# Two-layer decoder trunk with gated feed-forward blocks, windowed attention and retention

A Trainium2 kernel in Tile, and a series of changes to it. Each change is traced through the code, then its result is given.

The kernel runs two layers of feed-forward, mixer (windowed attention plus retention) and feed-forward over 512 tokens, each followed by a scaled residual and a layer norm. Weights are loaded by DMA into two `raw` slots and split into a high and a low unit (six slots per tag in the `unit` pool), and `mm3` adds three TensorE products per operand pair into PSUM. In feed-forward blocks 2 to 10, seven half-size products with sums of weight and activation quarters replace eight. `Weights.pump` loads and splits ahead of use, limited by `LOOK` and `UBUFS`, while `step` interleaves generator tasks such as `attention`, `retention` and `y_to_xT` with the projections. Semaphores are generated from the traced reads and writes, and a tile's slot is released after all its accessors.

## The inputs

The reference program's inputs, by name, type and shape:

~~~text
x: float32 [1, 512, 1024]
w_in: float32 [2, 1024, 2816]
w_out: float32 [2, 1024, 1024]
attn_sinks: float32 [2, 8]
ffn1_w_gu: float32 [2, 1024, 5632]
ffn1_w_down: float32 [2, 2816, 1024]
ffn2_w_gu: float32 [2, 1024, 5632]
ffn2_w_down: float32 [2, 2816, 1024]
ln1_g: float32 [2, 1024]
ln1_b: float32 [2, 1024]
ln2_g: float32 [2, 1024]
ln2_b: float32 [2, 1024]
ln3_g: float32 [2, 1024]
ln3_b: float32 [2, 1024]
~~~

## The kernel

This version passes the check below.

~~~python
import math
from contextlib import ExitStack
import concourse.bass as bass
from concourse import mybir
from concourse.masks import make_identity
F32 = mybir.dt.float32
F32R = mybir.dt.float32r
AF = mybir.ActivationFunctionType
ALU = mybir.AluOpType
AX = mybir.AxisListType
PSUM = bass.MemoryType.PSUM
DEPTH = 2
SEQ = 512
D = 1024
DFF = 2816
P = 128
KC = D // P
NFP = DFF // 256
NF = DFF // P
NT = SEQ // P
HD = 64
ALPHA = (2 * DEPTH) ** 0.25
LN_EPS = 1e-5
GN_EPS = 1e-6
SCALE = HD ** -0.5
TAIL = 4
SEVEN = (2, 3, 4, 5, 6, 7, 8, 9, 10)
UBUFS = 6
LOOK = 6
DELAY = (4, 3, 9, 9)
QA, KA, VA, QR, KR, VR, GR = 0, 512, 640, 768, 1280, 1792, 2304
NOSYNC = mybir.DependencyInfo(mybir.DependencyClass.NoSync, mybir.DependencyReason.DATA)
class Weights:
    def __init__(self, T, items):
        self.T, self.items = T, items
        self.emitted = self.taken = self.out = 0
        self.ready = []
        self.raws, self.nraw = {}, 0
    def pump(self):
        while self.emitted < len(self.items) and self.emitted < self.taken + LOOK:
            raw, load, pool, cut = self.items[self.emitted]
            if pool is None and self.out >= UBUFS:
                return
            self.load(raw, load)
            if pool is None:
                self.out += 1
                hi, lo = self.T.units()
            else:
                hi, lo = pool()
            self.ready.append(cut(self.raws[raw], hi, lo))
            self.emitted += 1
            for r2, l2, _, _ in self.items[self.emitted :]:
                if r2 != raw:
                    self.load(r2, l2)
                    break
    def load(self, raw, fn):
        if raw not in self.raws:
            self.raws[raw] = fn()
    def take(self):
        self.out += 1
        return self.T.units()
    def get(self):
        self.pump()
        self.taken += 1
        return self.ready.pop(0)
    def done(self, n=1):
        self.out -= n
        self.pump()
class Trunk:
    def __init__(self, tc, ctx):
        self.tc, self.nc = tc, tc.nc
        self.n = 0
        self.now = 0
        self.pin = True
        self.tasks = []
        self.later = []
        nc = self.nc
        self.base = ctx.enter_context(tc.tile_pool(name="base", bufs=1))
        self.rawp = ctx.enter_context(tc.tile_pool(name="rawp", bufs=2))
        self.unit = ctx.enter_context(tc.tile_pool(name="unit", bufs=UBUFS))
        self.small = ctx.enter_context(tc.tile_pool(name="small", bufs=4))
        self.psum = ctx.enter_context(tc.tile_pool(name="psum", bufs=8, space=PSUM))
        self.ident = self.base.tile([P, P], F32, name="ident")
        make_identity(nc, self.ident)
        self.mhalf = self.base.tile([P, 8], F32, name="mhalf")
        nc.vector.memset(self.mhalf, -0.5)
        self.xh = self.base.tile([P, KC, SEQ], F32R, name="xh")
        self.xl = self.base.tile([P, KC, SEQ], F32R, name="xl")
        self.Y = self.base.tile([P, NT, D], F32, name="Y")
    def spawn(self, gen, delay=0):
        task = [self.now + delay, gen]
        self.tasks.append(task)
        return task
    def run(self, task):
        w = next(task[1], None)
        if w is None:
            self.tasks.remove(task)
            return False
        task[0] = self.now + w
        return True
    def step(self):
        self.now += 1
        for task in list(self.tasks):
            while task in self.tasks and task[0] <= self.now:
                self.run(task)
    def finish(self, tasks):
        for task in tasks:
            while task in self.tasks:
                self.run(task)
    def nm(self, s):
        self.n += 1
        return f"{s}_{self.n}"
    def ps(self):
        return self.psum.tile([P, 512], F32, tag="ps", name=self.nm("ps"))
    def raw(self):
        return self.rawp.tile([P, 2048], F32, tag="raw", name=self.nm("raw"))
    def units(self, pool=None, tag="u", bufs=None):
        pool = pool or self.unit
        kw = {} if bufs is None else {"bufs": bufs}
        hi = pool.tile([P, 1024], F32R, tag=tag + "h", name=self.nm("uh"), **kw)
        lo = pool.tile([P, 1024], F32R, tag=tag + "l", name=self.nm("ul"), **kw)
        return hi, lo
    def split(self, hi, lo, src):
        a = self.nc.scalar.copy(hi, src)
        b = self.nc.vector.tensor_sub(lo, src, hi.bitcast(F32))
        if self.pin:
            self.tc.keep_in_program_order(a)
            self.tc.keep_in_program_order(b)
    def mm3(self, out, a, b, start, stop):
        (ah, al), (bh, bl) = a, b
        mm = self.nc.tensor.matmul
        mm(out, ah, bh, start=start, stop=False)
        mm(out, ah, bl, start=False, stop=False)
        mm(out, al, bh, start=False, stop=stop)
    def chain(self, ins, prev):
        if prev is not None:
            self.tc.add_manual_dep(ins.ins, prev.ins.name, NOSYNC, reason="bank order")
        return ins
    def cols_item(self, w, c0, key):
        def load():
            v = self.raw().rearrange("p (k c) -> p k c", k=KC)
            src = w[:, c0 : c0 + 256].rearrange("(k p) c -> p k c", p=P)
            if self.later is not None:
                self.later.append(lambda: self.nc.sync.dma_start(v[:, :, P:], src[:, :, P:]))
                self.nc.sync.dma_start(v[:, :, :P], src[:, :, :P])
            else:
                self.nc.sync.dma_start(v, src)
            return v
        def cut(c):
            def go(v, hi, lo):
                hv, lv = (t.rearrange("p (k c) -> p k c", k=KC) for t in (hi, lo))
                self.split(hv, lv, v[:, :, c * P : (c + 1) * P])
                return hv, lv
            return go
        return [(key, load, None, cut(c)) for c in range(2)]
    def pair_item(self, w, c0, key):
        load = self.cols_item(w, c0, key)[0][1]
        def cut(c):
            def go(v, hi, lo):
                r = v[:, :, c * P : (c + 1) * P].rearrange("p k (h i e) -> p k h i e", h=2, e=2)
                h5, l5 = (t.rearrange("p (k h e i) -> p k h e i", k=KC, h=2, e=2) for t in (hi, lo))
                for e in range(2):
                    self.split(h5[:, :, :, e, :], l5[:, :, :, e, :], r[:, :, :, :, e])
                return [t.rearrange("p (k c) -> p k c", k=KC) for t in (hi, lo)]
            return go
        return [(key, load, None, cut(c)) for c in range(2)]
    def heads_item(self, w, cp, key):
        def load():
            v = self.raw().rearrange("p (k v e) -> p k v e", k=KC, v=2)
            for kv in range(2):
                c0 = QA + kv * 256 + cp * P
                self.nc.sync.dma_start(v[:, :, kv, :], w[:, c0 : c0 + P].rearrange("(k p) c -> p k c", p=P))
            return v
        def cut(c):
            def go(v, hi, lo):
                h4, l4 = (t.rearrange("p (k v e) -> p k v e", k=KC, v=2) for t in (hi, lo))
                self.split(h4, l4, v[:, :, :, c * HD : (c + 1) * HD])
                return [t.rearrange("p (k c) -> p k c", k=KC) for t in (hi, lo)]
            return go
        return [(key, load, None, cut(c)) for c in range(2)]
    def wide_item(self, w, c0, kh, key):
        def load():
            v = self.raw().rearrange("p (k c) -> p k c", k=4)
            self.nc.sync.dma_start(v, w[kh * 512 : (kh + 1) * 512, c0 : c0 + 512].rearrange("(k p) c -> p k c", p=P))
            return v
        def cut(j):
            def go(v, hi, lo):
                hv, lv = (t.rearrange("p (k c) -> p k c", k=2) for t in (hi, lo))
                self.split(hv, lv, v[:, 2 * j : 2 * j + 2, :])
                return hv, lv
            return go
        return [(key, load, None, cut(j)) for j in range(2)]
    def rows_item(self, w, r0, key, pools, heads=False):
        def load():
            v = self.raw().rearrange("p (c n) -> p c n", c=2)
            if heads:
                for kv in range(2):
                    q0 = kv * 256 + r0 // 2
                    self.nc.sync.dma_start(v[kv * HD : (kv + 1) * HD],
                                           w[q0 : q0 + P, :].rearrange("(c p) n -> p c n", p=HD))
            else:
                self.nc.sync.dma_start(v, w[r0 : r0 + 256, :].rearrange("(c p) n -> p c n", p=P))
            return v
        def cut(c):
            def go(v, hi, lo):
                self.split(hi, lo, v[:, c, :])
                return hi, lo
            return go
        return [(key, load, pools[c], cut(c)) for c in range(2)]
    def seven_items(self, a, u):
        sums = {}
        def blocks(v):
            h = KC // 2
            return v[:, :h, :P], v[:, h:, :P], v[:, :h, P:], v[:, h:, P:]
        def wide(t):
            return t.rearrange("p (k c) -> p k c", k=KC)
        def first(v, hi, lo):
            hv, lv = wide(hi), wide(lo)
            self.split(hv, lv, v[:, :, :P])
            return hv, lv
        def s12(q):
            def go(v, hi, lo):
                s = sums[q] = self.gpool.tile([P, 4, KC // 2, P], F32, tag="S", name=self.nm("S"), bufs=2)
                a11, a12, a21, a22 = blocks(v)
                self.nc.vector.tensor_add(s[:, 0], a21, a22)
                self.nc.vector.tensor_sub(s[:, 1], s[:, 0], a11)
                hv, lv = wide(hi), wide(lo)
                self.split(hv, lv, s[:, 0:2].rearrange("p s k c -> p (s k) c"))
                return hv, lv
            return go
        def s34(q):
            def go(v, hi, lo):
                s = sums[q]
                a11, a12, a21, a22 = blocks(v)
                self.nc.vector.tensor_sub(s[:, 2], a11, a21)
                self.nc.vector.tensor_sub(s[:, 3], a12, s[:, 1])
                hv, lv = wide(hi), wide(lo)
                self.split(hv, lv, s[:, 2:4].rearrange("p s k c -> p (s k) c"))
                return hv, lv
            return go
        def last(v, hi, lo):
            hv, lv = wide(hi), wide(lo)
            for i, r in enumerate((self.W.raws[a[0][0]], v)):
                ks = slice(i * (KC // 2), (i + 1) * (KC // 2))
                self.split(hv[:, ks], lv[:, ks], blocks(r)[3])
            return hv, lv
        (ka, la, _, _), (ku, lu, _, _) = a[0], u[0]
        return [(ka, la, None, first), (ka, la, None, s12(0)), (ka, la, None, s34(0)), (ku, lu, None, last),
                (ku, lu, None, first), (ku, lu, None, s12(1)), (ku, lu, None, s34(1))]
    def ffn_items(self, gu, down, key):
        items = []
        for fp in range(NFP):
            a = self.cols_item(gu, fp * 256, (key, "a", fp))
            u = self.cols_item(gu, DFF + fp * 256, (key, "u", fp))
            if fp == 0:
                items += [a[0], u[0], a[1], u[1]]
            else:
                items += self.seven_items(a, u) if fp in SEVEN else a + u
        for fp in range(NFP):
            late = [self.tail_units if fp * 2 + c >= NF - TAIL else None for c in range(2)]
            items += self.rows_item(down, fp * 256, (key, "d", fp), late)
        return items
    def mix_items(self, w_in, w_out, key):
        items = self.cols_item(w_in, KA, (key, "kv"))
        for cp in range(2):
            items += self.heads_item(w_in, cp, (key, "q", cp))
        for kh in range(2):
            items += self.wide_item(w_in, VR, kh, (key, "vr", kh))
        for pp in range(2):
            k = self.pair_item(w_in, KR + pp * 256, (key, "kr", pp))
            q = self.pair_item(w_in, QR + pp * 256, (key, "qr", pp))
            items += k + q
        for kh in range(2):
            items += self.wide_item(w_in, GR, kh, (key, "gr", kh))
        for j in range(4):
            items += self.rows_item(w_out, j * 256, (key, "o", j), [self.out_units if j < 2 else None] * 2, j < 2)
        return items
    def proj(self, out, u, t0, t1):
        hv, lv = u
        for k in range(KC):
            self.mm3(out, (hv[:, k, :], lv[:, k, :]),
                     (self.xh[:, k, t0:t1], self.xl[:, k, t0:t1]), k == 0, k == KC - 1)
            if k == KC - 1 or (k == KC // 2 - 1 and t1 - t0 == SEQ):
                yield
    def projs(self, *args):
        for _ in self.proj(*args):
            self.step()
    def proj_tok(self, out, us, t):
        ts = slice(t * P, (t + 1) * P)
        for k in range(KC):
            hv, lv = us[k // 2]
            self.mm3(out, (self.xh[:, k, ts], self.xl[:, k, ts]), (hv[:, k % 2, :], lv[:, k % 2, :]),
                     k == 0, k == KC - 1)
            if k % 4 == 3:
                self.step()
    def to_xT(self, src, t, c0, dst=None):
        nc = self.nc
        xh, xl = dst or (self.xh, self.xl)
        b = self.ps()
        for c in range(4):
            nc.tensor.transpose(b[:, c * P : (c + 1) * P], src[:, c * P : (c + 1) * P], self.ident)
        bv = b.rearrange("p (c t) -> p c t", c=4)
        ts = slice(t * P, (t + 1) * P)
        self.split(xh[:, c0 : c0 + 4, ts], xl[:, c0 : c0 + 4, ts], bv)
    def y_to_xT(self, t):
        self.to_xT(self.Y[:, t, :512], t, 0)
        self.to_xT(self.Y[:, t, 512:], t, 4)
        yield 0
    def load_ln(self, pool, g, b, tag="ln"):
        gb = pool.tile([P, 2, D], F32, tag=tag, name=self.nm("ln"))
        self.nc.sync.dma_start(gb[:, 0, :], g.partition_broadcast(P))
        self.nc.sync.dma_start(gb[:, 1, :], b.partition_broadcast(P))
        return gb[:, 0, :], gb[:, 1, :]
    def norm(self, t, halves, gb, out=None, delay=4):
        nc = self.nc
        g, b = gb
        y = self.Y[:, t, :]
        st = self.small.tile([P, 2, 6], F32, tag="st", name=self.nm("st"))
        for h in range(2):
            hs = slice(h * 512, (h + 1) * 512)
            nc.vector.scalar_tensor_tensor(out=y[:, hs], in0=y[:, hs], scalar=ALPHA, in1=halves[h],
                                           op0=ALU.mult, op1=ALU.add)
            nc.vector.bn_stats(out=st[:, h, :], in_=y[:, hs])
        mv = self.small.tile([P, 2], F32, tag="mv", name=self.nm("mv"))
        nc.vector.bn_aggr(out=mv, in_=st)
        ve = self.small.tile([P, 1], F32, tag="ve", name=self.nm("ve"))
        nc.vector.tensor_scalar_add(ve, mv[:, 1:2], LN_EPS)
        rs = self.small.tile([P, 1], F32, tag="rs", name=self.nm("rs"))
        nc.gpsimd.tensor_tensor(out=rs, in0=ve, in1=self.mhalf[:, 0:1], op=ALU.pow)
        nc.vector.scalar_tensor_tensor(out=y, in0=y, scalar=mv[:, 0:1], in1=g, op0=ALU.subtract, op1=ALU.mult)
        parts = [slice(0, D)] if out is None else [slice(0, 512), slice(512, D)]
        for hs in parts:
            nc.vector.scalar_tensor_tensor(out=y[:, hs], in0=y[:, hs], scalar=rs, in1=b[:, hs],
                                           op0=ALU.mult, op1=ALU.add)
            if out is not None:
                nc.sync.dma_start(out[t * P : (t + 1) * P, hs], y[:, hs])
        if out is None:
            self.pend.append(self.spawn(self.y_to_xT(t), delay))
    def tail_units(self):
        return self.units(self.fpool, "tl", TAIL)
    def ffn(self, g, b, out=None):
        nc, tc, W = self.nc, self.tc, self.W
        with ExitStack() as ctx:
            hpool = ctx.enter_context(tc.tile_pool(name=self.nm("ffnh"), bufs=1))
            gctx = ExitStack()
            gp = self.gpool = gctx.enter_context(tc.tile_pool(name=self.nm("ffng"), bufs=1))
            hT = hpool.tile([P, NF, SEQ], F32, name=self.nm("hT"))
            H = KC // 2
            Th = gp.tile([P, 4, H, 256], F32R, name=self.nm("Th"))
            Tl = gp.tile([P, 4, H, 256], F32R, name=self.nm("Tl"))
            def sums_of_x():
                x = hT[:, NF - KC :, :]
                B = [[x[:, i * H : (i + 1) * H, j * 256 : (j + 1) * 256] for j in range(2)] for i in range(2)]
                for i in range(2):
                    ks = slice(i * H, (i + 1) * H)
                    for j in range(2):
                        ts = slice(j * 256, (j + 1) * 256)
                        nc.vector.tensor_add(B[i][j], self.xh[:, ks, ts].bitcast(F32), self.xl[:, ks, ts].bitcast(F32))
                        yield 1
                for i, (dst, p_, q_) in enumerate(((B[0][0], B[0][1], B[0][0]), (B[0][1], B[1][1], B[0][1]),
                                                   (B[1][1], B[1][1], B[0][0]), (B[1][0], B[1][0], B[1][1]))):
                    nc.vector.tensor_sub(dst, p_, q_)
                    self.split(Th[:, i], Tl[:, i], dst)
                    yield 1
            def product(out, u, ui, b):
                for k in range(H):
                    self.mm3(out, (u[0][:, ui * H + k, :], u[1][:, ui * H + k, :]),
                             (b[0][:, k, :], b[1][:, k, :]), k == 0, k == H - 1)
            def xb(i, j):
                return [v[:, i * H : (i + 1) * H, j * 256 : (j + 1) * 256] for v in (self.xh, self.xl)]
            def tb(i):
                return Th[:, i], Tl[:, i]
            T1, T3, T2, T4 = (tb(i) for i in range(4))
            def seven(u0, getu, q, u22):
                w, x, y, z = (self.ps() for _ in range(4))
                lo, hi = slice(0, 256), slice(256, 512)
                C = gp.tile([P, 5, 256], F32, tag="C", name=self.nm("C"), bufs=2)
                p1 = gp.tile([P, 256], F32, tag="p1", name=self.nm("p1"), bufs=2)
                t = gp.tile([P, 512], F32, tag="t2", name=self.nm("t2"), bufs=2)
                two = lambda v: v.rearrange("p (b c) -> p b c", b=2)
                product(w[:, lo], u0, 0, xb(0, 0))
                nc.scalar.copy(p1, w[:, lo])
                product(x[:, hi], u0, 1, xb(1, 0))
                W.done()
                self.step()
                us = getu()
                product(y[:, lo], us, 0, T1)
                product(x[:, lo], us, 1, T2)
                W.done()
                self.step()
                nc.vector.tensor_add(C[:, 0:2], p1[:, None, :].to_broadcast([P, 2, 256]), two(x))
                us = getu()
                product(y[:, hi], us, 0, T3)
                nc.vector.tensor_add(two(t), C[:, 0:1, :].to_broadcast([P, 2, 256]), two(y))
                product(z[:, lo], us, 1, xb(1, 1))
                W.done()
                self.step()
                nc.vector.tensor_add(C[:, 4], t[:, hi], y[:, lo])
                u22 = u22 or getu()
                product(z[:, hi], u22, q, T4)
                self.step()
                nc.vector.tensor_add(C[:, 2:4], two(t), two(z))
                return C[:, 1:5].rearrange("p b c -> p (b c)"), u22
            def glu7(fp):
                a, u22 = seven(W.get(), W.get, 0, None)
                nc.scalar.activation(a, a, AF.Silu)
                u, _ = seven(W.get(), W.get, 1, u22)
                W.done()
                nc.vector.scalar_tensor_tensor(out=hT[:, 2 * fp : 2 * fp + 2, :].rearrange("p f t -> p (f t)"), in0=u,
                                               scalar=0.5, in1=a, op0=ALU.mult, op1=ALU.mult)
            def gate(f, a, u, t0, t1):
                sa = gp.tile([P, 512], F32, tag="t2", name=self.nm("t2"), bufs=2)
                nc.scalar.activation(sa[:, : t1 - t0], a[:, : t1 - t0], AF.Silu)
                nc.vector.scalar_tensor_tensor(out=hT[:, f, t0:t1], in0=u[:, : t1 - t0], scalar=0.5,
                                               in1=sa[:, : t1 - t0], op0=ALU.mult, op1=ALU.mult)
            def glu(au, f, t0, t1):
                a, u = self.ps(), self.ps()
                self.projs(a[:, : t1 - t0], au[0], t0, t1)
                self.projs(u[:, : t1 - t0], au[1], t0, t1)
                gate(f, a, u, t0, t1)
            for fp in range(NFP):
                if fp == 0:
                    us = [W.get() for _ in range(6)]
                    self.pin = False
                    au = [us[0:2], us[2:4]]
                    self.finish(self.pend[:2])
                    more = []
                    for t0 in (0, 256):
                        for c in range(2):
                            glu(au[c], c, t0, t0 + 256)
                            if t0:
                                W.done(2)
                        self.finish(self.pend[2:])
                        if not t0:
                            xs = self.spawn(sums_of_x(), 1)
                        self.pend = []
                        more.append(self.ps())
                        self.projs(more[-1][:, :256], us[4], t0, t0 + 256)
                    W.done()
                    continue
                if fp == 1:
                    a1, u0 = us[5], W.get()
                    for i in range(2):
                        t0 = i * 256
                        u = self.ps()
                        self.projs(u[:, :256], u0, t0, t0 + 256)
                        gate(2, more[i], u, t0, t0 + 256)
                    W.done()
                    u1 = W.get()
                    glu((a1, u1), 3, 0, SEQ)
                    W.done(2)
                    continue
                if fp == NFP - 1:
                    early = W.take()
                    hv = [v.rearrange("p (f t) -> p f t", f=2) for v in early]
                    self.split(hv[0], hv[1], hT[:, 0:2, :])
                if fp in SEVEN:
                    self.finish([xs])
                    glu7(fp)
                    continue
                a0, a1, u0 = W.get(), W.get(), W.get()
                glu((a0, u0), fp * 2, 0, SEQ)
                W.done(2)
                u1 = W.get()
                glu((a1, u1), fp * 2 + 1, 0, SEQ)
                W.done(2)
            gctx.close()
            pool = self.fpool = ctx.enter_context(tc.tile_pool(name=self.nm("ffnd"), bufs=1))
            acc = [[self.ps() for _ in range(2)] for _ in range(NT)]
            def halves():
                for f in range(2):
                    yield hv[0][:, f, :], hv[1][:, f, :]
                for f in range(2, NF):
                    hh = pool.tile([P, 512], F32R, tag="hh", name=self.nm("hh"), bufs=TAIL)
                    hl = pool.tile([P, 512], F32R, tag="hl", name=self.nm("hl"), bufs=TAIL)
                    self.split(hh, hl, hT[:, f, :])
                    yield hh, hl
            def down(f, u, h, t, q):
                ts = slice(t * P, (t + 1) * P)
                hs = slice(q * 512, (q + 1) * 512)
                self.mm3(acc[t][q], (h[0][:, ts], h[1][:, ts]), (u[0][:, hs], u[1][:, hs]), f == 0, f == NF - 1)
            split = halves()
            ahead = [next(split), next(split)]
            for f in range(NF - TAIL):
                if f == NF // 3:
                    gb = self.load_ln(pool, g, b)
                u, h = W.get(), ahead.pop(0)
                ahead.append(next(split))
                for t in range(NT):
                    for q in range(2):
                        down(f, u, h, t, q)
                    if t % 2:
                        self.step()
                W.done(2 if f == 1 else 1)
            ahead += list(split)
            us = [W.get() for _ in range(TAIL)]
            self.pend = []
            for t in range(NT):
                for q in range(2):
                    for i in range(TAIL):
                        down(NF - TAIL + i, us[i], ahead[i], t, q)
                    self.step()
                self.norm(t, acc[t], gb, out, DELAY[t])
    def big(self, shape, dt=F32):
        return self.mpool.tile(shape, dt, tag="t4k", name=self.nm("b"), bufs=8)
    def out_units(self):
        return self.big([P, 1024], F32R), self.big([P, 1024], F32R)
    def tmp(self, tag, bufs, dt=F32):
        return self.cpool.tile([P, 512], dt, tag=tag, name=self.nm(tag), bufs=bufs)
    def mixer(self, sinks, cst, g, b):
        nc, tc, W = self.nc, self.tc, self.W
        with ExitStack() as ctx:
            cp = self.cpool = ctx.enter_context(tc.tile_pool(name=self.nm("mixc"), bufs=1))
            pool = self.mpool = ctx.enter_context(tc.tile_pool(name=self.nm("mix"), bufs=1))
            self.c = {}
            c = self.c
            def const(name, tag=None):
                ap = cst[name]
                c[name] = cp.tile(list(ap.shape), F32, tag=tag or name, name=self.nm(name))
                nc.sync.dma_start(c[name], ap)
            const("ropeC", "cos")
            const("ropeS", "sin")
            for name in ("band", "causal", "diag", "rsc"):
                const(name)
            sk = c["sk"] = cp.tile([P, 8], F32, name=self.nm("sk"))
            nc.sync.dma_start(sk, sinks.partition_broadcast(P))
            c["nsk"] = cp.tile([P, 8], F32, name=self.nm("nsk"))
            nc.vector.tensor_scalar_mul(c["nsk"], sk, -1.0)
            self.kT = [self.tmp("qk", 6, F32R) for _ in range(2)]
            vaT = self.tmp("rr", 7)
            va = self.va = [cp.tile([P, 2, NT, P], F32R, name=self.nm("va")) for _ in range(2)]
            self.qT = [[self.big([P, 2, SEQ], F32R) for _ in range(2)] for _ in range(2)]
            for v in va:
                for kv in range(2):
                    nc.gpsimd.memset(v[:, kv, :, (1 - kv) * HD : (2 - kv) * HD].bitcast(F32), 0.0)
            self.O = pool.tile([P, NT, 512], F32, name=self.nm("O"))
            yah = pool.tile([P, 4, SEQ], F32R, name=self.nm("yah"))
            yal = pool.tile([P, 4, SEQ], F32R, name=self.nm("yal"))
            self.ya = (yah, yal)
            vr = self.vr = pool.tile([P, NT, 512], F32, tag="vr", name=self.nm("vr"))
            def emit_T(kind, u, t0, t1):
                n = t1 - t0
                b_ = self.ps()
                self.projs(b_[:, :n], u, t0, t1)
                C, S = c["ropeC"][:, t0:t1], c["ropeS"][:, t0:t1]
                if kind == "v":
                    nc.scalar.copy(vaT[:, t0:t1], b_[:, :n])
                    return
                r_ = self.tmp("rr", 7)
                self.rotate(r_[:, :n], b_, C, S, n)
                if kind == "k":
                    hi, lo = (x[:, t0:t1] for x in self.kT)
                else:
                    hi, lo = (x[:, kind % 2, t0:t1] for x in self.qT[kind // 2])
                self.split(hi, lo, r_[:, :n])
            first = [(kind, W.get()) for kind in ("k", "v", 0, 1, 2)]
            self.finish(self.pend[:2])
            for kind, u in first:
                if kind in (1, 2):
                    self.finish([self.pend[1 + kind]])
                emit_T(kind, u, 0, 256)
            self.pend = []
            for kind, u in first:
                emit_T(kind, u, 256, SEQ)
                W.done()
            emit_T(3, W.get(), 0, SEQ)
            W.done()
            const("retC", "cos")
            const("retS", "sin")
            b_ = self.ps()
            for n in range(NT):
                nc.tensor.transpose(b_[:, n * P : (n + 1) * P], vaT[:, n * P : (n + 1) * P], self.ident)
            for kv in range(2):
                cs = slice(kv * HD, (kv + 1) * HD)
                self.split(va[0][:, kv, :, cs], va[1][:, kv, :, cs], b_.rearrange("p (n c) -> p n c", n=NT)[:, :, cs])
            att, ret = [], []
            us = [W.get() for _ in range(4)]
            for t in range(NT):
                acc = self.ps()
                self.proj_tok(acc, us, t)
                if t == 0:
                    for n in range(NT):
                        rec = {}
                        for kv in range(2):
                            att.append(self.spawn(self.attention(n, kv, rec), 2 * (2 * n + kv)))
                nc.scalar.copy(vr[:, t, :], acc)
            W.done(4)
            for pp in range(2):
                kq = [[None, None], [None, None]]
                for i in range(2):
                    for cc in range(2):
                        b_ = self.ps()
                        self.projs(b_, W.get(), 0, SEQ)
                        W.done()
                        dst = self.tmp("qk", 6)
                        self.rotate(dst, b_, c["retC"], c["retS"], SEQ)
                        kq[cc][i] = dst
                        if i:
                            ret.append(self.spawn(self.retention(pp * 2 + cc, kq[cc][1], kq[cc][0]), 2))
            us = [W.get() for _ in range(4)]
            gates = []
            for t in range(NT):
                acc = self.ps()
                self.proj_tok(acc, us, t)
                sg = self.tmp("rr", 7)
                nc.scalar.activation(sg, acc, AF.Silu)
                gates.append(sg)
                if t == 2:
                    self.finish(att)
                    self.finish(ret)
                    gb = self.load_ln(pool, g, b, "vr")
            W.done(4)
            def gated(t):
                nc.vector.tensor_mul(gates[t], gates[t], self.O[:, t, :])
                yield 0
                self.to_xT(gates[t], t, 0)
            gd = [self.spawn(gated(0), 0)]
            self.finish(gd)
            gd = [None] + [self.spawn(gated(t), 4 * (t - 1) + 1) for t in range(1, NT)]
            wo = [W.get() for _ in range(8)]
            self.pend = []
            for t in range(NT):
                acc = [self.ps() for _ in range(2)]
                ts = slice(t * P, (t + 1) * P)
                for j in range(8):
                    if j == 4 and t:
                        self.finish([gd[t]])
                    yh, yl = self.ya if j < 4 else (self.xh, self.xl)
                    cc = j % 4
                    for h in range(2):
                        hs = slice(h * 512, (h + 1) * 512)
                        self.mm3(acc[h], (yh[:, cc, ts], yl[:, cc, ts]), (wo[j][0][:, hs], wo[j][1][:, hs]),
                                 j == 0, j == 7)
                    if j % 2:
                        self.step()
                self.norm(t, acc, gb)
            W.done(4)
    def rotate(self, dst, src, C, S, n):
        nc = self.nc
        sw = self.tmp("sw", 2)
        for q in range(4):
            o = q ^ 1
            nc.scalar.copy(sw[q * 32 : q * 32 + 32, :n], src[o * 32 : o * 32 + 32, :n])
        nc.vector.tensor_mul(dst, src[:, :n], C)
        nc.gpsimd.tensor_mul(sw[:, :n], sw[:, :n], S)
        nc.vector.tensor_add(dst, dst, sw[:, :n])
    def attention(self, n, kv, rec):
        nc = self.nc
        c = self.c
        k0 = max(n - 1, 0) * P
        nk = (n + 1) * P - k0
        nb = nk // P
        ns = slice(n * P, (n + 1) * P)
        pr = slice(kv * HD, (kv + 1) * HD)
        hs = slice(kv * 4, kv * 4 + 4)
        den = self.small.tile([P, 4], F32, tag="den", name=self.nm("den"))
        s = self.big([P, 4, 2 * P])
        for c2 in range(2):
            sb = self.ps().rearrange("p (c k) -> p c k", c=2)
            q, k = self.qT[c2], self.kT
            for cc in range(2):
                self.mm3(sb[:, cc, :nk], (q[0][pr, cc, ns], q[1][pr, cc, ns]),
                         (k[0][pr, k0 : k0 + nk], k[1][pr, k0 : k0 + nk]), True, True)
            nc.vector.tensor_tensor(out=s[:, c2 * 2 : c2 * 2 + 2, :nk], in0=sb[:, :, :nk],
                                    in1=c["band"][:, None, 2 * P - nk :].to_broadcast([P, 2, nk]), op=ALU.min)
        m = self.small.tile([P, 4], F32, tag="m", name=self.nm("m"))
        nc.vector.tensor_reduce(out=m, in_=s[:, :, :nk], op=ALU.max, axis=AX.X)
        nc.vector.scalar_tensor_tensor(out=m, in0=m, scalar=-SCALE, in1=c["nsk"][:, hs], op0=ALU.mult, op1=ALU.min)
        es = self.small.tile([P, 4], F32, tag="es", name=self.nm("es"))
        nc.vector.tensor_add(es, m, c["sk"][:, hs])
        for cc in range(4):
            nc.scalar.activation(s[:, cc, :nk], s[:, cc, :nk], AF.Exp, bias=m[:, cc : cc + 1], scale=SCALE,
                                 accum_out=den[:, cc : cc + 1])
        nc.scalar.activation(es, es, AF.Exp)
        nc.vector.tensor_add(den, den, es)
        nc.vector.reciprocal(den, den)
        for cc in range(4):
            nc.scalar.activation(s[:, cc, :nk], s[:, cc, :nk], AF.Copy, scale=den[:, cc : cc + 1])
        yield 3
        pT = [self.big([P, 2, 512], F32R) for _ in range(2)]
        for kb in range(nb):
            tb = self.ps()
            for cc in range(4):
                nc.tensor.transpose(tb[:, cc * P : (cc + 1) * P], s[:, cc, kb * P : (kb + 1) * P], self.ident)
            self.split(pT[0][:, kb, :], pT[1][:, kb, :], tb)
        yield 1
        if kv == 0:
            rec["yb"] = self.ps()
        yb = rec["yb"]
        for kb in range(nb):
            blk = n - nb + 1 + kb
            self.mm3(yb, (self.va[0][:, kv, blk, :], self.va[1][:, kv, blk, :]), (pT[0][:, kb, :], pT[1][:, kb, :]),
                     kv == 0 and kb == 0, kv == 1 and kb == nb - 1)
        if kv == 1:
            self.split(self.ya[0][:, :, ns], self.ya[1][:, :, ns], yb.rearrange("p (c q) -> p c q", c=4))
    def retention(self, p, qT, kT):
        nc = self.nc
        c, vr, O = self.c, self.vr, self.O
        cj, wk, wq, g128 = (c["rsc"][:, i, :] for i in range(4))
        hp = slice(2 * p, 2 * p + 2)
        ST = []
        for h in range(2):
            pr = slice(h * HD, (h + 1) * HD)
            sb = self.ps()
            for n in range(NT):
                ns = slice(n * P, (n + 1) * P)
                nc.tensor.matmul(sb[:, ns], kT[pr, ns], qT[pr, ns], start=True, stop=True)
            st = self.tmp("rr", 7).rearrange("p (n i) -> p n i", n=NT)
            nc.vector.scalar_tensor_tensor(out=st, in0=sb.rearrange("p (n i) -> p n i", n=NT),
                                           scalar=cj[:, 2 * p + h : 2 * p + h + 1],
                                           in1=c["causal"][:, None, :].to_broadcast([P, NT, P]),
                                           op0=ALU.mult, op1=ALU.mult)
            ST.append(st)
        kb = self.ps()
        for n in range(NT - 1):
            ns = slice(n * P, (n + 1) * P)
            nc.tensor.transpose(kb[:, ns], kT[:, ns], self.ident)
        N3 = (NT - 1) * P
        kw = self.tmp("rr", 7)[:, :N3]
        nc.vector.tensor_tensor(out=kw.rearrange("p (n h e) -> p n h e", n=NT - 1, h=2),
                                in0=kb[:, :N3].rearrange("p (n h e) -> p n h e", n=NT - 1, h=2),
                                in1=wk[:, None, hp, None].to_broadcast([P, NT - 1, 2, HD]), op=ALU.mult)
        yield 1
        kvb = self.ps()
        for n in range(NT - 1):
            ns = slice(n * P, (n + 1) * P)
            nc.tensor.matmul(kvb[:, ns], kw[:, ns], vr[:, n, p * P : (p + 1) * P], start=True, stop=True)
        st = self.tmp("rr", 7)[:, :N3].rearrange("p (n e) -> p n e", n=NT - 1)
        nc.vector.tensor_tensor(out=st, in0=kvb[:, :N3].rearrange("p (n e) -> p n e", n=NT - 1),
                                in1=c["diag"][:, None, :].to_broadcast([P, NT - 1, P]), op=ALU.mult)
        for n in range(1, NT - 1):
            nc.vector.scalar_tensor_tensor(out=st[:, n, :], in0=st[:, n - 1, :], scalar=g128[:, p : p + 1],
                                           in1=st[:, n, :], op0=ALU.mult, op1=ALU.add)
        yield 1
        ob = self.ps()
        prev = None
        for n in range(NT):
            ns = slice(n * P, (n + 1) * P)
            if n:
                ins = nc.tensor.matmul(ob[:, ns], qT[:, ns], st[:, n - 1, :], start=True, stop=False)
                prev = self.chain(ins, prev)
            for h in range(2):
                o0 = n * P + h * HD
                ins = nc.tensor.matmul(ob[:, o0 : o0 + HD], ST[h][:, n, :],
                                       vr[:, n, p * P + h * HD : p * P + (h + 1) * HD],
                                       start=n == 0, stop=n == 0 or h == 1)
                prev = self.chain(ins, prev)
        G = 2 * NT
        oc = self.tmp("rr", 7).rearrange("p (n h e) -> p n h e", n=NT, h=2)
        nc.vector.tensor_tensor(out=oc, in0=ob.rearrange("p (n h e) -> p n h e", n=NT, h=2),
                                in1=wq[:, None, hp, None].to_broadcast([P, NT, 2, HD]), op=ALU.mult)
        ocg = oc.rearrange("p n h e -> p (n h) e")
        mu = self.small.tile([P, G], F32, tag="gmu", name=self.nm("gmu"))
        nc.vector.tensor_reduce(out=mu, in_=ocg, op=ALU.add, axis=AX.X)
        nc.vector.tensor_scalar_mul(mu, mu, 1.0 / HD)
        nc.vector.tensor_tensor(out=ocg, in0=ocg, in1=mu[:, :, None].to_broadcast([P, G, HD]), op=ALU.subtract)
        sq = self.tmp("rr", 7).rearrange("p (g e) -> p g e", g=G)
        nc.scalar.activation(sq, ocg, AF.Square)
        yield 1
        var = self.small.tile([P, G], F32, tag="gvar", name=self.nm("gvar"))
        nc.vector.tensor_reduce(out=var, in_=sq, op=ALU.add, axis=AX.X)
        nc.vector.tensor_scalar(out=var, in0=var, scalar1=1.0 / HD, scalar2=GN_EPS, op0=ALU.mult, op1=ALU.add)
        nc.gpsimd.tensor_tensor(out=var, in0=var, in1=self.mhalf[:, :G], op=ALU.pow)
        nc.vector.tensor_tensor(out=O[:, :, p * P : (p + 1) * P].rearrange("p n (h e) -> p n h e", h=2), in0=oc,
                                in1=var.rearrange("p (n h) -> p n h", n=NT)[:, :, :, None].to_broadcast([P, NT, 2, HD]),
                                op=ALU.mult)
def build(tc, x, w_in, w_out, sinks, f1gu, f1d, f2gu, f2d, l1g, l1b, l2g, l2b, l3g, l3b, cst, out):
    with ExitStack() as ctx:
        T = Trunk(tc, ctx)
        nc = tc.nc
        def load_x(t):
            nc.sync.dma_start(T.Y[:, t, :], x[0, t * P : (t + 1) * P, :])
        load_x(0)
        load_x(1)
        T.pend = [T.spawn(T.y_to_xT(t), DELAY[3]) for t in range(NT)]
        T.finish(T.pend[:2])
        items = []
        for l in range(DEPTH):
            items += T.ffn_items(f1gu[l], f1d[l], (l, 0))
            items += T.mix_items(w_in[l], w_out[l], (l, 1))
            items += T.ffn_items(f2gu[l], f2d[l], (l, 2))
        T.W = Weights(T, items)
        for i in (0, 1):
            T.W.load(items[i][0], items[i][1])
        for fn in T.later:
            fn()
        T.later = None
        load_x(2)
        load_x(3)
        for l in range(DEPTH):
            T.ffn(l1g[l], l1b[l])
            T.mixer(sinks[l], cst, l2g[l], l2b[l])
            T.ffn(l3g[l], l3b[l], out[0] if l == DEPTH - 1 else None)
def tables():
    import numpy as np
    f = np.float32
    pos = np.arange(SEQ, dtype=f)
    rope_f = f(10000.0) ** (-np.arange(0, HD, 2, dtype=f) / f(HD))
    ret_f = f(1.0) / (f(10000.0) ** np.linspace(0.0, 1.0, HD // 2, dtype=f))
    t = {}
    for nm, fr in (("rope", rope_f), ("ret", ret_f)):
        ang = (pos[:, None] * fr[None, :]).astype(f)
        c, s = np.cos(ang).T, np.sin(ang).T
        t[nm + "C"] = np.concatenate([c, c, c, c], 0)
        t[nm + "S"] = np.concatenate([-s, s, -s, s], 0)
    i, j = np.arange(P)[:, None], np.arange(P)[None, :]
    big = np.finfo(f).max
    t["band"] = np.concatenate([np.where(j > i, big, -big), np.where(j <= i, big, -big)], 1)
    t["causal"] = (j >= i).astype(f)
    t["diag"] = ((i // HD) == (j // HD)).astype(f)
    lg = np.log1p(-np.exp2(-5.0 - np.arange(8, dtype=np.float64)))
    a = np.arange(P, dtype=np.float64)[:, None]
    r = np.zeros((P, 4, 8))
    r[:, 0] = np.exp(-(a + 1.0) * lg) * SCALE
    r[:, 1] = np.exp((P - 1.0 - a) * lg) * SCALE
    r[:, 2] = np.exp((a + 1.0) * lg)
    g = np.exp(P * lg)
    for p in range(4):
        r[:HD, 3, p], r[HD:, 3, p] = g[2 * p], g[2 * p + 1]
    t["rsc"] = r
    return {n: np.ascontiguousarray(v, dtype=f) for n, v in t.items()}
_INS = ['x', 'w_in', 'w_out', 'attn_sinks', 'ffn1_w_gu', 'ffn1_w_down', 'ffn2_w_gu', 'ffn2_w_down',
        'ln1_g', 'ln1_b', 'ln2_g', 'ln2_b', 'ln3_g', 'ln3_b']
_OUTS = [((1, SEQ, D), 'float32')]
def kernel(**inputs):
    import numpy as _np
    import concourse.bacc as _bacc
    import concourse.tile as _tile
    from concourse import mybir as _mybir
    from concourse.bass_utils import run_bass_kernel_spmd as _run
    nc = _bacc.Bacc("TRN2", target_bir_lowering=False, num_devices=1, dynamic_dma_scratch_size=1024)
    arrays, args, cst = {}, [], {}
    for name in _INS:
        a = _np.ascontiguousarray(inputs[name])
        arrays[f"in_{name}_dram"] = a
        args.append(nc.dram_tensor(f"in_{name}_dram", a.shape, _mybir.dt.from_np(a.dtype), kind="ExternalInput").ap())
    for name, a in tables().items():
        arrays[f"c_{name}_dram"] = a
        cst[name] = nc.dram_tensor(f"c_{name}_dram", a.shape, _mybir.dt.from_np(a.dtype), kind="ExternalInput").ap()
    out = nc.dram_tensor("out_0_dram", _OUTS[0][0], F32, kind="ExternalOutput").ap()
    with _tile.TileContext(nc) as tc:
        build(tc, *args, cst, out)
    r = _run(nc, [arrays], core_ids=[0])
    return r.results[0]["out_0_dram"]
~~~

## The check

Each version is built for the chip and then run in the instruction-level simulator with its race detector on. The run must end, and the outputs must be finite and agree with the reference within bounds. A version can fail by a data race (a PSUM bank conflict among them), a semaphore race, a deadlock, NaN or inf, wrong values, a read of memory that it has not written, or a refusal by the build. The simulator fills memory that was never written with NaN and refuses most reads of bytes that still belong to an earlier tile. Tile gives a tile its slot at its first write; tiles of one tag take their slots in the order in which the code first writes them, while other ready work may be reordered; a deadlock over slots is found when the kernel is built.

## Change 1, to the kernel above

~~~diff
--- before.py
+++ after.py
@@ -780,7 +780,7 @@
             items += T.mix_items(w_in[l], w_out[l], (l, 1))
             items += T.ffn_items(f2gu[l], f2d[l], (l, 2))
         T.W = Weights(T, items)
-        for i in (0, 1):
+        for i in (0, 2):
             T.W.load(items[i][0], items[i][1])
         for fn in T.later:
             fn()
~~~

The change makes `build` call `T.W.load` ahead of time for `items[0]` and `items[2]` instead of `items[0]` and `items[1]`. Two things are to be checked: whether the raw tile of the first `u` item is loaded by `pump` before its `cut` reads it, and whether `T.later` replays the second-half DMA of every raw tile that `cols_item` loaded in halves.

In the first block `items += [a[0], u[0], a[1], u[1]]`, so `items[2]` carries the same key as `items[0]`. `if raw not in self.raws` makes the second early call do nothing, and `build` loads only the gate tile. In `pump`, item 0 is cut, `emitted` becomes 1, and the loop over `self.items[self.emitted :]` meets the `u` key at once and loads it. Item 1, the first reader of that tile, is cut in the next pass. The tile is the second on two `raw` slots, so its DMA waits for no release.

The one early `load` issues columns `:P` and appends one function to `later`; `for fn in T.later` issues columns `P:` before item 2 cuts them. `T.later = None` follows, so the `u` tile and every later `cols_item` tile arrive whole through `self.nc.sync.dma_start(v, src)`. The Trainium skill's page "DMA: Bandwidth & Descriptors" says a shared queue does not order two DMAs, but here every cut has its own traced writer to wait for.

Verdict: it passes the check.

Result: the version passed the check.

## Change 2, on top of change 1

~~~diff
--- before.py
+++ after.py
@@ -71,9 +71,7 @@
         self.tc, self.nc = tc, tc.nc
         self.n = 0
         self.now = 0
-        self.pin = True
         self.tasks = []
-        self.later = []
         nc = self.nc
         self.base = ctx.enter_context(tc.tile_pool(name="base", bufs=1))
         self.rawp = ctx.enter_context(tc.tile_pool(name="rawp", bufs=2))
@@ -121,11 +119,8 @@
         lo = pool.tile([P, 1024], F32R, tag=tag + "l", name=self.nm("ul"), **kw)
         return hi, lo
     def split(self, hi, lo, src):
-        a = self.nc.scalar.copy(hi, src)
-        b = self.nc.vector.tensor_sub(lo, src, hi.bitcast(F32))
-        if self.pin:
-            self.tc.keep_in_program_order(a)
-            self.tc.keep_in_program_order(b)
+        self.nc.scalar.copy(hi, src)
+        self.nc.vector.tensor_sub(lo, src, hi.bitcast(F32))
     def mm3(self, out, a, b, start, stop):
         (ah, al), (bh, bl) = a, b
         mm = self.nc.tensor.matmul
@@ -139,12 +134,7 @@
     def cols_item(self, w, c0, key):
         def load():
             v = self.raw().rearrange("p (k c) -> p k c", k=KC)
-            src = w[:, c0 : c0 + 256].rearrange("(k p) c -> p k c", p=P)
-            if self.later is not None:
-                self.later.append(lambda: self.nc.sync.dma_start(v[:, :, P:], src[:, :, P:]))
-                self.nc.sync.dma_start(v[:, :, :P], src[:, :, :P])
-            else:
-                self.nc.sync.dma_start(v, src)
+            self.nc.sync.dma_start(v, w[:, c0 : c0 + 256].rearrange("(k p) c -> p k c", p=P))
             return v
         def cut(c):
             def go(v, hi, lo):
@@ -252,10 +242,7 @@
         for fp in range(NFP):
             a = self.cols_item(gu, fp * 256, (key, "a", fp))
             u = self.cols_item(gu, DFF + fp * 256, (key, "u", fp))
-            if fp == 0:
-                items += [a[0], u[0], a[1], u[1]]
-            else:
-                items += self.seven_items(a, u) if fp in SEVEN else a + u
+            items += self.seven_items(a, u) if fp in SEVEN else a + u
         for fp in range(NFP):
             late = [self.tail_units if fp * 2 + c >= NF - TAIL else None for c in range(2)]
             items += self.rows_item(down, fp * 256, (key, "d", fp), late)
@@ -421,8 +408,7 @@
             for fp in range(NFP):
                 if fp == 0:
                     us = [W.get() for _ in range(6)]
-                    self.pin = False
-                    au = [us[0:2], us[2:4]]
+                    au = [(us[0], us[2]), (us[1], us[3])]
                     self.finish(self.pend[:2])
                     more = []
                     for t0 in (0, 256):
@@ -782,9 +768,6 @@
         T.W = Weights(T, items)
         for i in (0, 2):
             T.W.load(items[i][0], items[i][1])
-        for fn in T.later:
-            fn()
-        T.later = None
         load_x(2)
         load_x(3)
         for l in range(DEPTH):
~~~

The change removes `pin` and `later`, loads every `cols_item` raw tile with one DMA, and puts the first block's items in the order `a + u`, with `au` indexed to suit. Two things are to be checked: whether each pair in `au` holds a gate unit and its matching up unit, and whether unpinned splits, with `done(2)` freeing `us[0]` and `us[2]` first, still get their slots without deadlock.

The six `W.get()` calls return, in order, `a[0], a[1], u[0], u[1]` of block 0 and `a[0], a[1]` of block 1. So `us[0]` and `us[1]` are gate units of column halves 0 and 1, and `us[2]` and `us[3]` are the up units of the same halves. `au = [(us[0], us[2]), (us[1], us[3])]` joins equal halves.

Each unit tag has `UBUFS` = 6 slots, and `pump` returns while `out >= UBUFS`. At `t0` = 256 the last products that read `us[0]` and `us[2]` are traced before `W.done(2)`, which lowers `out` to 4 and admits items 6 and 7.

On the two `raw` slots, the third tile is requested after item 2, when items 0 and 1, the only readers of the first, already stand in front. The fourth is requested after item 4, behind items 2 and 3. Each of these releases depends on earlier code only, so they form no circle without the pins. The data still order each split: DMA, then `hi`, then `lo`.

Verdict: it passes the check.

Result: the version passed the check.

## Change 3, on top of change 2

~~~diff
--- before.py
+++ after.py
@@ -542,8 +542,8 @@
             first = [(kind, W.get()) for kind in ("k", "v", 0, 1, 2)]
             self.finish(self.pend[:2])
             for kind, u in first:
-                if kind in (1, 2):
-                    self.finish([self.pend[1 + kind]])
+                if kind == 2:
+                    self.finish(self.pend[2:])
                 emit_T(kind, u, 0, 256)
             self.pend = []
             for kind, u in first:
@@ -662,7 +662,7 @@
         nc.vector.reciprocal(den, den)
         for cc in range(4):
             nc.scalar.activation(s[:, cc, :nk], s[:, cc, :nk], AF.Copy, scale=den[:, cc : cc + 1])
-        yield 3
+        yield 2
         pT = [self.big([P, 2, 512], F32R) for _ in range(2)]
         for kb in range(nb):
             tb = self.ps()
~~~

The change makes the mixer finish `self.pend[2:]` together before kind 2, and shortens the first wait in `attention` from 3 steps to 2. Two things are to be checked: whether token columns 256 and up of `xh` and `xl` are written before any `emit_T` reads them, and whether the `t4k` tiles `s` and `pT`, in their new order of first writes, always get one of the 8 slots.

`pend` holds four `y_to_xT` tasks, one per 128 tokens. `self.finish(self.pend[:2])` writes columns 0 to 255 before the first loop, whose five `emit_T(kind, u, 0, 256)` calls read only those. Kind 2 is the last in that loop and stands behind `self.finish(self.pend[2:])`. Columns 256 to 511 are therefore written before their first reader, `emit_T(kind, u, 256, SEQ)`.

Of the 8 `t4k` slots `qT` holds 4. Counted from the spawn, task 0 writes `s` at step 1 and task i at step 2i; `pT` follows two steps later and its readers one step after that. At the first `pT`, `s` of tasks 0 and 1 are live: 4 + 2 + 2 = 8. From step 4 on, a `pT` pair meets only its own `s`, 4 + 1 + 2 = 7, and the next `s` comes after that one's last read, again 7.

Task 7 ends at step 17. `out_units` first uses the tag after step 20, when all eight slots can be released.

Verdict: it passes the check.

Result: the version passed the check.

## Change 4, on top of change 1

~~~diff
--- before.py
+++ after.py
@@ -252,10 +252,7 @@
         for fp in range(NFP):
             a = self.cols_item(gu, fp * 256, (key, "a", fp))
             u = self.cols_item(gu, DFF + fp * 256, (key, "u", fp))
-            if fp == 0:
-                items += [a[0], u[0], a[1], u[1]]
-            else:
-                items += self.seven_items(a, u) if fp in SEVEN else a + u
+            items += self.seven_items(a, u) if fp in SEVEN else a + u
         for fp in range(NFP):
             late = [self.tail_units if fp * 2 + c >= NF - TAIL else None for c in range(2)]
             items += self.rows_item(down, fp * 256, (key, "d", fp), late)
@@ -422,7 +419,7 @@
                 if fp == 0:
                     us = [W.get() for _ in range(6)]
                     self.pin = False
-                    au = [us[0:2], us[2:4]]
+                    au = [(us[0], us[2]), (us[1], us[3])]
                     self.finish(self.pend[:2])
                     more = []
                     for t0 in (0, 256):
@@ -784,7 +781,6 @@
             T.W.load(items[i][0], items[i][1])
         for fn in T.later:
             fn()
-        T.later = None
         load_x(2)
         load_x(3)
         for l in range(DEPTH):
~~~

The change lists the first block's items as `a + u`, re-indexes `au` to match, and drops the line `T.later = None`. Two things are to be checked: whether each pair in `au` joins a gate unit with the up unit of the same columns, and whether columns `P:` of every raw tile that `cols_item` loads after `build` has run `T.later` are written before they are read.

With `a + u`, the first four units are gate 0, gate 1, up 0 and up 1. `au = [(us[0], us[2]), (us[1], us[3])]` joins gate and up units of equal columns, so the pairing holds.

`build` loads the keys of items 0 and 2, and the loop replays both second halves. After it `T.later` is still a list, so `if self.later is not None` holds for every later `cols_item` load. Each writes columns `:P` and appends the function for `P:` to a list that no line walks again. Block 1's tiles already lack that half.

In block 2, `s12` of the gate tile runs `self.nc.vector.tensor_add(s[:, 0], a21, a22)`, and both operands are columns `P:`. Having no writer, the add waits for no DMA. It is traced after `self.pin = False`, and its output is the first of two `S` tiles, so nothing holds it behind block 1's pinned splits. It is ready before any load into that memory and reads bytes never written.

Verdict: it reads memory that it has not written, or goes out of bounds.

Result: the version read memory that it had not written, or went out of bounds.

~~~text
RuntimeError: Attempt to read data for sbuf tensor raw_42_374 (id: 35) accessed memory that's uninitialized
~~~

## Change 5, on top of change 2

~~~diff
--- before.py
+++ after.py
@@ -42,6 +42,10 @@
             if pool is None and self.out >= UBUFS:
                 return
             self.load(raw, load)
+            for r2, l2, _, _ in self.items[self.emitted + 1 :]:
+                if r2 != raw:
+                    self.load(r2, l2)
+                    break
             if pool is None:
                 self.out += 1
                 hi, lo = self.T.units()
@@ -49,10 +53,6 @@
                 hi, lo = pool()
             self.ready.append(cut(self.raws[raw], hi, lo))
             self.emitted += 1
-            for r2, l2, _, _ in self.items[self.emitted :]:
-                if r2 != raw:
-                    self.load(r2, l2)
-                    break
     def load(self, raw, fn):
         if raw not in self.raws:
             self.raws[raw] = fn()
~~~

The change moves the prefetch of the next raw tile in `pump` from after the current item's `cut` to before it. Two things are to be checked: whether the slice `self.items[self.emitted + 1 :]` selects the same next raw as the old loop did, and whether that raw can get one of the two `raw` slots when `last` in `seven_items` has yet to read `self.W.raws[a[0][0]]`.

In the version it starts from, the loop began at `self.emitted` after the increment; the new slice begins at `self.emitted + 1` before it. That is the same item, compared with the same `raw`. `self.load(raw, load)` still comes first, so the raw tiles keep their order.

In a plain block the next gate tile is requested at the first up item, behind both cuts of the tile whose slot it takes. In a seven block, `first`, `s12(0)` and `s34(0)` carry the gate key and `last` carries the up key. At `last` the loop skips three more up items and requests the next tile (the next block's, or after block 10 the first down rows) while both `raw` slots are held.

That DMA needs a release. `last` reads `self.W.raws[a[0][0]]` and `v`, both loaded by DMAs earlier in the code, and writes units that the `out` test has admitted. It needs nothing from the new tile, so it completes. The gate tile then has no accessor left, its slot is released, and the waiting DMA takes it.

Verdict: it passes the check.

Result: the version passed the check.

## Change 6, on top of change 1

~~~diff
--- before.py
+++ after.py
@@ -140,7 +140,7 @@
         def load():
             v = self.raw().rearrange("p (k c) -> p k c", k=KC)
             src = w[:, c0 : c0 + 256].rearrange("(k p) c -> p k c", p=P)
-            if self.later is not None:
+            if self.pin:
                 self.later.append(lambda: self.nc.sync.dma_start(v[:, :, P:], src[:, :, P:]))
                 self.nc.sync.dma_start(v[:, :, :P], src[:, :, :P])
             else:
@@ -252,10 +252,7 @@
         for fp in range(NFP):
             a = self.cols_item(gu, fp * 256, (key, "a", fp))
             u = self.cols_item(gu, DFF + fp * 256, (key, "u", fp))
-            if fp == 0:
-                items += [a[0], u[0], a[1], u[1]]
-            else:
-                items += self.seven_items(a, u) if fp in SEVEN else a + u
+            items += self.seven_items(a, u) if fp in SEVEN else a + u
         for fp in range(NFP):
             late = [self.tail_units if fp * 2 + c >= NF - TAIL else None for c in range(2)]
             items += self.rows_item(down, fp * 256, (key, "d", fp), late)
@@ -784,7 +781,6 @@
             T.W.load(items[i][0], items[i][1])
         for fn in T.later:
             fn()
-        T.later = None
         load_x(2)
         load_x(3)
         for l in range(DEPTH):
~~~

The change makes `cols_item` choose half loads by `self.pin`, lists the first block's items as `a + u`, and drops `T.later = None`. Two things are to be checked: whether every second-half DMA appended to `later` while `pin` is true is issued before its columns are read, and whether `au = [us[0:2], us[2:4]]` pairs each gate unit with its up unit under the new item order.

`build` puts the second halves of block 0's gate and up tiles into `later` and walks the list once. `self.pin` stays true until six `W.get()` calls have returned. Inside the first of them, `pump` cuts items 0 to 5, loading block 1's gate tile after item 2 and its up tile after item 4. Both take the `if self.pin` branch: columns `:P` are loaded, and the function for `P:` goes into a list that no line walks again.

Item 5, `cut(1)` of block 1's gate tile, reads columns `P:`. This tile is the third on two `raw` slots and takes the slot of block 0's gate tile, whose readers, items 0 and 1, are done. The bytes in `P:` still belong to that earlier tile, and the read is refused. A chip would use block 0's gate weights.

`au` is a second fault: `us[0:2]` are two gate units and `us[2:4]` two up units. It only alters values compared at the end, so the read is met first.

Verdict: it reads memory that it has not written, or goes out of bounds.

Result: the version read memory that it had not written, or went out of bounds.

~~~text
RuntimeError: Attempt to read data for sbuf tensor raw_18_139 (id: 22) accessed memory that's potentially conflicting with
  - raw_5_110 (line 116, 
~~~
